# A change to a kernel

A Trainium2 kernel in raw Bass. Each change is traced through the code before it is run; then its result is given, and at the end why.

## The inputs

From the reference program:

~~~python
D_MODEL = 1024
BATCH = 1
SEQ = 256
DEPTH = 2
N_MIXERS = 2
SB_HEADS = 16
SB_HEAD_DIM = D_MODEL // SB_HEADS
SB_BLOCK = 128
RET_HEADS = 4
RET_QK_DIM = D_MODEL // RET_HEADS
RET_V_DIM = 2 * D_MODEL // RET_HEADS
RET_CHUNK = 128
ROPE_BASE = 10000.0
MLP_HIDDEN = 4 * D_MODEL
RMS_EPS = 1e-6
GN_EPS = 1e-6
N_SB_LAYERS = (DEPTH + N_MIXERS - 1) // N_MIXERS
N_RET_LAYERS = DEPTH // N_MIXERS
F32 = jnp.float32
DEPTH_2 = 1
N_META = 16
BLOCK = 128
PAD = BLOCK - N_META
EPS = 1e-6
NEG_INF = -1e30
H_A = 8
DK_A = 128
DV_A = 128
CONV_K = 4
CHUNK = 64
H_B = 8
DH_B = 128
FORGET_BIAS = 2.0
N_KEYS = 128
N_EXPERTS = N_KEYS * N_KEYS
H_P = 8
D_QP = 256
TOPK = 16
PEER_BLOCK = 256
A_QK = H_A * DK_A
A_V = H_A * DV_A
B_W = H_B * DH_B
BRANCH_W = A_V
CONV_CH = 2 * A_QK + A_V
IN_SIZES = (CONV_CH, A_V, H_A, H_A, 3 * B_W, H_B, 2 * D_MODEL)
IN_COLS = 2 * A_QK + 2 * A_V + 2 * H_A + 3 * B_W + H_B + 2 * D_MODEL
_drawn_inputs = setup_inputs
def setup_inputs(seed=0):
    out = dict(first_inputs(seed))
    for name, value in second_inputs(seed + 1).items():
        if name != "x":
            out[name + "_2"] = value
    return out
def setup_inputs(seed=0):
    import zlib
    import numpy as np
    out = dict(_drawn_inputs(seed))
    spreads = {}
    factors = {'norm_mix_2': 4.606,
     'o_norm_a_2': 8.0,
     'q_norm_b_2': 8.0,
     'k_norm_b_2': 8.0,
     'f_bias_2': 4.861,
     'norm_ffn_2': 8.0,
     'peer_wq_2': 4.04,
     'peer_sub_keys_2': 3.98,
     'expert_u_2': 4.446,
     'expert_v_2': 4.003}
    for name, (base, spread) in spreads.items():
        noise = np.random.default_rng([zlib.crc32(name.encode()), seed]).standard_normal(out[name].shape)
        drawn = base * np.exp(spread * noise) if base else spread * noise
        out[name] = jnp.asarray(drawn.astype(out[name].dtype))
    for name, factor in factors.items():
        out[name] = (out[name] * factor).astype(out[name].dtype)
    return out
~~~

## The kernel

This version passes the check below. Parts that the changes do not touch are left out, as marked.

~~~python
from contextlib import ExitStack
import numpy as np
import concourse.bass as bass
from concourse import mybir
F32 = mybir.dt.float32
F32R = mybir.dt.float32r
I32 = mybir.dt.int32
U32 = mybir.dt.uint32
ALU = mybir.AluOpType
ACT = mybir.ActivationFunctionType
AX = mybir.AxisListType.X
P = 128
D = 1024
# ... lines 14 to 16 left out
META = 16
SM = META + S
# ... lines 19 to 21 left out
H2, DH = 8, 128
HG = 4
# ... lines 24 to 38 left out
QUARTER = P // 4
# ... lines 40 to 57 left out
def weight_stream(a):
    w_in = a["w_in_2"][0]
    at = np.cumsum([0, CONV_CH, D, H2, H2, CONV_CH, H2, 2 * D])
    sb, ret = a["w_sb_in"][0], a["w_ret_in"][0]
    parts = [
# ... lines 63 to 75 left out
def pack(arrays):
    where, at = {}, 0
    for name, v in arrays.items():
        where[name] = (v.shape[0], at, v.shape[1])
        at += v.shape[1]
    return np.concatenate([np.pad(v, ((0, P - v.shape[0]), (0, 0))) for v in arrays.values()], 1), where
def shape_constants():
    p, f = np.arange(P)[:, None], np.arange(P)[None, :]
    c = {}
    c["ident"] = (p == f)
    c["ones"] = np.ones((P, P))
    c["from_here"] = (p >= f)
    before = (p < f)
    c["sb_keep"] = np.concatenate([before, np.ones((P, P)), before], 1)
    c["sb_cap"] = np.where(c["sb_keep"] > 0, 0.0, NEG)
    inv = (1.0 / (np.float32(10000.0) ** np.linspace(0, 1, P, dtype=np.float32))).astype(np.float32)
    ang = (np.arange(S, dtype=np.float32)[None, :] * inv[:, None]).astype(np.float32)
    c["cos"], c["sin"] = np.cos(ang), np.sin(ang)
    lg = np.log1p(-np.exp2(-5.0 - np.arange(RET_H)))
    rel = np.concatenate([f - p, f + P - p, f - p], 1).astype(np.float64)
    c["decay"] = np.concatenate([np.where(rel >= 0, np.exp(g * np.maximum(rel, 0)), 0) for g in lg], 1) * RET_QK ** -0.5
    c["earlier"] = (p < f)
    c["not_later"] = (p <= f)
    c["merge"] = np.concatenate([((p >> l) == (f >> l) + 1) & ((p >> l) % 2 == 1)
                                 for l in range(7)], 1)
    c["next"] = (p % 2 == 0) & (f == p + 1)
    c["causal"] = np.concatenate([np.zeros((P, SM - P)), np.where(f <= p, 0.0, NEG)], 1)
# ... lines 103 to 112 stand in the diff
    conv = a["conv_w_2"][0].reshape(CONV_K, CONV_CH // P, P).transpose(2, 1, 0).reshape(P, -1)
    v = {
        "g_mix0": per_partition(a["g_mix"][0]), "g_mix1": per_partition(a["g_mix"][1]),
        "g_mlp0": per_partition(a["g_mlp"][0]), "g_mlp1": per_partition(a["g_mlp"][1]),
# ... lines 117 to 122 left out
    rows = {"g_final": a["g_final"], "g_peer": a["norm_ffn_2"][0]}
    v.update({k: np.broadcast_to(x, (P, D)) for k, x in rows.items()})
    v["keys"] = a["peer_sub_keys_2"][0].transpose(3, 1, 0, 2).reshape(P, -1)
    return {k: np.ascontiguousarray(x) for k, x in v.items()}
# ... lines 127 to 134 left out
class Steps:
    def __init__(self, nc, name):
        self.sem, self.n = nc.alloc_semaphore(name), 0
    def of(self, ins):
        ins.then_inc(self.sem, 1)
# ... lines 140 to 167 left out
ROW_BUFFER, ROW_TURN, ROW_PRIOR = [], [], []
# ... lines 169 to 182 left out
class Program:
    def __init__(self, nc, ins, out, where):
        self.nc, self.ins, self.out, self.where = nc, ins, out, where
# ... lines 186 to 188 left out
    def place(self, name, shape, dt=F32):
        n = 4 * int(np.prod(shape[1:]))
        t = self.nc.alloc_sbuf_tensor_at(name, shape, dt, offset=self.top)
        self.top += (n + 31) // 32 * 32
        self.most = max(self.most, self.top)
        return t
    def place_constants(self, group):
        t = self.place("sb_" + group, [P, self.ins["constants_" + group].shape[1]])
        for name, (rows, at, n) in self.where[group].items():
            self.C[name] = t[0:rows, at:at + n]
        return t
    def memory(self):
        nc = self.nc
        self.top = self.most = (nc.sbuf_base + 63) // 32 * 32
        self.C = {}
        self.psum = nc.alloc_psum_tensor("banks", [P, 8 * BANK], F32)
        slots = self.top
# ... lines 206 to 208 left out
        after_slots = self.top
        self.h = self.place("h", [P, NT, D])
        after_h = self.top
        self.x = [self.place(n, [P, KD, SM], F32R) for n in ("x_hi", "x_lo")]
        after_x = self.top
# ... lines 214 to 220 left out
        self.final_sum = self.place("final_sum", [P, NT])
        self.mixer_root = self.place("mixer_root", [P, NT])
        self.power = self.place("power", [P, 1])
# ... lines 224 to 230 stand in the diff
        self.junk_v = self.place("junk_v", [P, D])
        self.junk_a = self.place("junk_a", [P, D])
        self.diag_root = [self.place(f"diag_root{t}", [P, P]) for t in range(NT)]
        self.turns = [self.place("root_" + n, [P, S]) for n in ("cos", "sin")]
        stage = self.top
        self.top = stage
# ... lines 237 to 243 left out
        self.top = stage
# ... lines 245 to 247 left out
        mlp_end = self.top
        self.top = stage
        self.ret_g = self.place("ret_g", [P, NT, 2 * D])
        self.ret_v = self.place("ret_v", [P, NT, 2 * D])
        self.ret_qk = self.place("ret_qk", [P, 16, S])
        self.ret_tmp = self.place("ret_tmp", [P, 4, S])
# ... lines 254 to 260 stand in the diff
        self.small = [self.place("small_" + n, [P, KD, SMALL_W], F32R) for n in ("hi", "lo")]
        self.conv_in = self.place("conv_in", [P, 8, CONV_K - 1 + SM])
        self.conv_sq = [self.place(f"conv_sq{j}", [P, H2, SM]) for j in range(2)]
        self.top = max(self.top, mlp_end)
        self.hg = self.place("h_gained", [P, NT, D])
        self.meta_rows = self.place("meta_normed", [META, D])
        self.top = delta
        self.d_wide, self.d_meta = {}, {}
        def matrices(n):
            self.d_wide[n] = self.place(n, [P, 2, HG * P])
            self.d_meta[n] = self.place(n + "m", [META, HG * META])
        for old, new in (("dkb", "dM"), ("dgam", "dB")):
            at = self.top
            matrices(new)
            end, self.top = self.top, at
            if new == "dB":
                self.d_rhs, self.d_vn = self.place("drhs", [P, HG * P]), self.place("dvn", [P, HG * P])
                self.top = at
            kept = self.place(old, [P, HG, SM])
            self.top = max(self.top, end)
            self.d_kb, self.d_gam = (kept, None) if old == "dkb" else (self.d_kb, kept)
        at = self.top
        self.d_states = self.place("dS", [P, 2, HG * P])
        self.top = at
# ... lines 285 to 289 left out
        self.d_ktail = self.place("dkt", [P, 3, HG * P])
        self.d_bv = self.place("dbv", [P, 3, HG * P])
        after_delta = self.top
        self.top = delta
# ... lines 294 to 298 left out
        at = self.top
        self.fa_sq = self.place("fa_sq", [P, 2, H2, SM])
        after_sq, self.top = self.top, at
        self.branch = [[self.place(f"branch_{n}0", [P, KD, S], F32R) for n in ("hi", "lo")]]
        self.top = max(self.top, after_sq, after_delta)
        at = self.top
        self.branch.append([self.place(f"branch_{n}1", [P, KD, SM], F32R) for n in ("hi", "lo")])
        self.top = at
        self.fa_qkv = self.place("fa_qkv", [P, 3 * H2, SM])
        self.y[0], self.y[1] = self.place("gates_a", [P, KD, S]), self.y[0]
        self.top = before_mixer
# ... lines 310 to 316 left out
        self.top = rest
# ... lines 318 to 327 left out
        self.index = self.place("index", [P, UNITS, TOPK], I32)
# ... lines 329 to 333 left out
        self.top = slots
# ... lines 335 to 338 left out
        self.top = after_h
# ... lines 340 to 342 left out
    def signals(self):
# ... lines 344 to 360 left out
        self.st, at = {}, 0
# ... lines 362 to 406 left out
        (self.sb_log, self.sb_kept, self.sb_capped, self.sb_out_hi) = (
            nc.alloc_semaphore("sb_" + n) for n in ("log_made", "kept", "capped", "out_hi"))
# ... lines 409 to 418 left out
        (self.small_hi_made, self.small_lo_made, self.small_done, self.lam_exp_b, self.lam_exp_a, self.lam_y, self.lam_soft,
         self.lam_cum, self.lam_eg, self.lam_tail, self.lam_ready, self.tok_turned, self.tok_ready) = (
            nc.alloc_semaphore(n) for n in (
# ... lines 422 to 432 left out
        self.rows_spread = nc.alloc_semaphore("rows_spread")
# ... lines 434 to 437 left out
        for group in range(2):
# ... lines 439 to 451 left out
        (self.indexed, self.neg_top, self.gate_exp, self.dots, self.gelu, self.coefs, self.diags, self.added, self.final) = (
            nc.alloc_semaphore(n) for n in ("indices", "neg_top", "gate_exp", "dots", "gelu", "coefs", "diagonals", "rows_added",
# ... lines 454 to 456 left out
    def bank(self, b, width=BANK):
        return self.psum[:, b * BANK:b * BANK + width]
    def banks(self, first, n, width=BANK):
# ... lines 460 to 472 left out
    def sync_ahead(self, b):
        j = b - (N_BLOCKS - AHEAD)
        self.sp.dma_start(self.ahead[j][:, :], self.ins["weights"][b]).then_inc(self.ahead_full[j], 16)
# ... lines 476 to 480 left out
    def scalar_split(self, b):
# ... lines 482 to 488 left out
        for p in range(PARTS):
            f = slice(p * n, (p + 1) * n)
            self.act.activation(self.w_hi[b % SLOTS][:, f], raw[:, f], ACT.Copy).then_inc(self.hi_made, 1)
    def vector_split(self, b):
# ... lines 493 to 495 left out
        for p in range(PARTS):
            f = slice(p * n, (p + 1) * n)
            self.dve.wait_ge(self.hi_made, PARTS * b + p + 1)
            self.dve.tensor_tensor(self.w_lo[b % SLOTS][:, f], self.landing(b)[0][:, f], self.w_hi[b % SLOTS][:, f],
                                   ALU.subtract).then_inc(self.lo_made, 1)
    def vector_split_rest(self, b):
        f = slice(BLK // PARTS, BLK)
        self.dve.wait_ge(self.hi_made, PARTS * (b + 1))
        self.dve.tensor_tensor(self.w_lo[b % SLOTS][:, f], self.landing(b)[0][:, f], self.w_hi[b % SLOTS][:, f],
                               ALU.subtract).then_inc(self.lo_made, PARTS)
    def gpsimd_split_first(self, b):
        f = slice(0, BLK // PARTS)
        self.pool.wait_ge(self.hi_made, PARTS * b + 1)
        self.pool.tensor_tensor(self.w_lo[b % SLOTS][:, f], self.landing(b)[0][:, f], self.w_hi[b % SLOTS][:, f],
                                ALU.subtract).then_inc(self.lo_by_pool, 1)
# ... lines 511 to 519 left out
    def tensor_cols(self, name, x, width, turned=None, s0=0, s1=None):
# ... lines 521 to 642 left out
    def scalar_turned(self, name, gain, k0, k1):
        for k in range(k0, k1):
            self.act.wait_ge(self.turned.sem, self.turned.at(name, k + 1))
            self.act.activation(self.x[0][:, k, 0:S], self.turned_bank(name, k), ACT.Copy, scale=gain[:, k:k + 1]).then_inc(self.turned_hi.sem, 1)
    def vector_turned(self, name, gain, k0, k1):
        for k in range(k0, k1):
            self.dve.wait_ge(self.turned_hi.sem, self.turned_hi.at(name, k + 1))
            self.dve.scalar_tensor_tensor(self.x[1][:, k, 0:S], self.turned_bank(name, k), gain[:, k:k + 1], self.x[0][:, k, 0:S], ALU.mult,
                                          ALU.subtract).then_inc(self.turned_lo.sem, 1)
# ... lines 652 to 657 left out
    def scalar_put(self, name, dst, width):
        st = self.st[name]
        for s in range(st.n):
            self.act.wait_ge(self.blocks_read, st.first + s + 1)
            self.scalar_split(st.first + s + SLOTS)
            if s % 2 == 1:
                self.act.activation(dst[:, 2 * s:2 * s + 2, :], self.cols_bank(name, s, width), ACT.Copy).then_inc(self.freed_a.sem, 1)
    def vector_put(self, name, dst, width):
        st = self.st[name]
        for s in range(st.n):
            self.dve.wait_ge(self.blocks_read, st.first + s + 1)
            self.vector_split(st.first + s + SLOTS)
            if s % 2 == 0:
                self.dve.tensor_copy(dst[:, 2 * s:2 * s + 2, :], self.cols_bank(name, s, width)).then_inc(self.freed_v.sem, 1)
# ... lines 672 to 696 left out
    def scalar_diag(self, name, roots):
        self.act.wait_ge(self.rooted.sem, self.rooted.at(name, 2))
        self.act.activation(self.diag_root[1][:, :], self.C["ident"][:, :], ACT.Copy, scale=roots[:, 1:2]).then_inc(self.diag_a.sem, 1)
# ... lines 700 to 821 left out
    def scalar_stick(self):
# ... lines 823 to 826 left out
        act.dma_start(self.t_first[:, :], self.ins["constants_first"]).then_inc(self.first_landed, 16)
# ... lines 828 to 832 left out
        act.activation(self.junk_a[:, 0:S], self.bank(0, S), ACT.Copy, scale=SB_D ** -0.5).then_inc(self.roots_moved.sem, 1)
        qk = self.st["sb_qk"].first
        self.scalar_split(qk + SLOTS)
        for i in range(1, 5):
            c = 2 * (i - 1)
            act.wait_ge(self.blocks_read, qk + 2 * i)
            act.activation(self.sb_qk[:, 8 + c:10 + c, :], self.bank(5).rearrange("p (two n) -> p two n", two=2),
                           ACT.Copy).then_inc(self.sb_put_k, 1)
# ... lines 841 to 858 left out
        act.dma_start(self.t_always[:, :], self.ins["constants_always"]).then_inc(self.always_landed, 16)
        act.dma_start(self.meta[:, :], self.ins["meta"]).then_inc(self.meta_landed, 16)
    def scalar_stick_soft(self, c):
# ... lines 862 to 869 left out
        act.activation(self.sb_z[:, c % 3, :, S:384], z[:, :, S:384], ACT.Copy, scale=self.rstd[:, 1:2]).then_inc(self.attention["moved"].sem, 1)
# ... lines 871 to 877 left out
    def scalar_stick_out(self, c):
        self.act.wait_ge(*self.attended("values", "sb", c + 1))
        self.act.activation(self.sb_o[0][:, c, :], self.bank(2 * (c % 2), S), ACT.Copy).then_inc(self.sb_out_hi, 1)
# ... lines 881 to 936 left out
    def vector_stick_diff(self, c):
# ... lines 938 to 941 left out
        dve.tensor_tensor(self.sb_a[:, b], self.sb_z[:, c % 3], self.banks(2 * b, 2, 384), ALU.subtract).then_inc(self.attention["differences"].sem, 1)
    def vector_stick_out(self, c):
        dve = self.dve
        dve.wait_ge(self.sb_out_hi, c + 1)
        dve.tensor_tensor(self.sb_o[1][:, c, :], self.bank(2 * (c % 2), S), self.sb_o[0][:, c, :], ALU.subtract).then_inc(self.attention["outputs"].sem, 1)
# ... lines 947 to 984 left out
    def vector_mlp(self, i):
# ... lines 986 to 988 left out
        for s in range(st.n):
# ... lines 990 to 994 left out
            dve.tensor_tensor(self.mlp[1][:, 2 * s:2 * s + 2, :], self.mlp_sq[:, s % 2], self.mlp[0][:, 2 * s:2 * s + 2, :],
                              ALU.subtract).then_inc(self.cols_done_v.sem, 1)
# ... lines 997 to 1092 left out
    def scalar_retention(self):
# ... lines 1094 to 1097 left out
        for hd in range(RET_H):
            for gate, dst, func, put in ((0, self.ret_v, ACT.Copy, self.ret_v_put), (1, self.ret_g, ACT.Silu, self.ret_g_put)):
# ... lines 1100 to 1103 left out
                for t in range(NT):
                    act.activation(dst[:, t, self.head_columns(hd)], self.bank(4 + 2 * gate + t), func,
                                   scale=self.rstd[:, t:t + 1]).then_inc(put, 1)
# ... lines 1107 to 1115 left out
    def scalar_retention_turned(self, hd):
        for i in range(2):
            self.act.wait_ge(self.turned.sem, self.turned.at("ret_out", 2 * hd + i + 1))
            self.act.activation(self.ret_o[0][:, 4 * hd + 2 * i:4 * hd + 2 * i + 2, :],
                                self.bank(2 + i).rearrange("p (two n) -> p two n", two=2), ACT.Copy).then_inc(self.turned_hi.sem, 1)
    def vector_rotate(self, key, pair):
# ... lines 1122 to 1136 left out
        dve.tensor_tensor(x0, x0, w0, ALU.subtract).then_inc(self.ret_rotated, 1)
# ... lines 1138 to 1199 left out
    def vector_retention_turned(self, hd):
        for i in range(2):
            at = slice(4 * hd + 2 * i, 4 * hd + 2 * i + 2)
            self.dve.wait_ge(self.turned_hi.sem, self.turned_hi.at("ret_out", 2 * hd + i + 1))
            self.dve.tensor_tensor(self.ret_o[1][:, at, :], self.bank(2 + i).rearrange("p (two n) -> p two n", two=2),
                                   self.ret_o[0][:, at, :], ALU.subtract).then_inc(self.turned_lo.sem, 1)
# ... lines 1206 to 1214 left out
    def vector_meta(self):
        dve = self.dve
        dve.wait_ge(self.meta_landed, 16)
        dve.tensor_tensor_reduce(self.meta_rows[:, :], self.meta[:, :], self.meta[:, :], 1.0, 0.0, ALU.mult, ALU.add,
                                 self.stat[0:META, 2:3]).then_inc(self.squared_v.sem, 1)
    def gpsimd_meta(self):
# ... lines 1221 to 1224 left out
        pool.tensor_tensor(self.rstd[0:META, 2:3], r[0:META, 6:7], self.power[0:META, :], ALU.pow).then_inc(self.rooted.sem, 1)
    def vector_last_rows(self):
        dve, st = self.dve, self.st["mlp_down1"]
        dve.wait_ge(self.rooted.sem, self.rooted.at("meta", 1))
        dve.tensor_scalar(self.meta_rows[:, :], self.meta[:, :], self.rstd[0:META, 2:3], None, ALU.mult).then_inc(self.meta_normed, 1)
        for u in range(2):
            for kb in range(8):
# ... lines 1232 to 1245 left out
                if (u, kb) == (1, 4):
                    dve.wait_ge(self.turned.sem, self.turned.at("mixer", 1))
                    dve.tensor_tensor(self.meta_scaled(), self.bank(0, KD * META).rearrange("p (k n) -> p k n", k=KD),
                                      self.C["g_mixer"][:, :, None].to_broadcast([P, KD, META]), ALU.mult).then_inc(self.pieces_scaled, 1)
# ... lines 1250 to 1260 left out
    def scalar_last_rows(self):
# ... lines 1262 to 1265 left out
        act.activation(self.x[0][:, :, 0:META], self.meta_scaled(), ACT.Copy).then_inc(self.turned_hi.sem, 1)
# ... lines 1267 to 1278 left out
        act.activation(self.small[0][:, :, :], self.C["small"].rearrange("p (k n) -> p k n", k=KD), ACT.Copy).then_inc(self.small_hi_made, 1)
        self.scalar_split(st.first + st.n - 1 + SLOTS)
    def gpsimd_between(self):
        pool = self.pool
        for name, roots, sums, made in (("mixer", self.mixer_root, self.mixer_sum, self.mixer_sums), ("final", self.rstd, self.final_sum, self.final_sums)):
            pool.wait_ge(made, 1)
# ... lines 1285 to 1312 left out
    def scalar_mixer_norm(self):
        self.act.wait_ge(self.turned.sem, self.turned.at("mixer", 4))
        self.act.activation(self.junk_a[:, 0:S], self.bank(2, S), ACT.Copy).then_inc(self.roots_moved.sem, 1)
        for k in range(KD):
            self.act.wait_ge(self.pieces_scaled, k + 2)
            self.act.activation(self.x[0][:, k, META:SM], self.piece_scaled(k), ACT.Copy).then_inc(self.turned_hi.sem, 1)
    def vector_mixer_norm(self):
        dve = self.dve
        dve.wait_ge(self.turned_hi.sem, self.turned_hi.at("mixer", 1))
        dve.tensor_tensor(self.x[1][:, :, 0:META], self.meta_scaled(), self.x[0][:, :, 0:META], ALU.subtract).then_inc(self.turned_lo.sem, 1)
        dve.wait_ge(self.small_hi_made, 1)
        dve.tensor_tensor(self.small[1][:, :, :], self.C["small"].rearrange("p (k n) -> p k n", k=KD), self.small[0][:, :, :],
                          ALU.subtract).then_inc(self.small_lo_made, 1)
        dve.wait_ge(self.turned_lo.sem, self.turned_lo.at("mixer", 1))
        dve.wait_ge(self.roots_moved.sem, self.roots_moved.at("mixer", 1))
        for k in range(KD + 1):
# ... lines 1329 to 1333 left out
            if k:
                dve.wait_ge(self.turned_hi.sem, self.turned_hi.at("mixer", k + 1))
                dve.tensor_tensor(self.x[1][:, k - 1, META:SM], self.piece_scaled(k - 1), self.x[0][:, k - 1, META:SM],
                                  ALU.subtract).then_inc(self.turned_lo.sem, 1)
        self.vector_split(self.st["mlp_down1"].first + self.st["mlp_down1"].n - 1 + SLOTS)
        for t in range(NT):
# ... lines 1340 to 1354 stand in the diff
        pe = self.pe
        pe.wait_ge(self.small_lo_made, 1)
        for k in range(KD):
            mm = self.product(self.bank(6, SM)[0:SMALL_W, :], [y[:, k, :] for y in self.small], [y[:, k, :] for y in self.x],
                              k == 0, k == KD - 1)
        mm.then_inc(self.small_done, 1)
    def scalar_lam(self, i):
        act, row = self.act, self.row
        if i == 0:
            act.preload_act_table_set(LN_EXP)
            act.wait_ge(self.small_done, 1)
            act.activation(row("u"), self.small_rows(0), ACT.Exp, scale=-1.0).then_inc(self.lam_exp_b, 1)
            act.activation(self.stat[0:H2, 0:1], self.C["a_log"][:, :], ACT.Exp).then_inc(self.lam_exp_a, 1)
        elif i == 2:
            act.wait_ge(self.lam_cum, 1)
            act.activation(row("eG"), row("G"), ACT.Exp).then_inc(self.lam_eg, 1)
            for c, n in TILES:
                act.activation(row("tail")[:, c:c + n], row("G")[:, c:c + n], ACT.Exp, scale=-1.0,
                               bias=row("G")[:, c + n - 1:c + n]).then_inc(self.lam_tail, 1)
        else:
# ... lines 1375 to 1377 left out
            act.activation(row("t"), row("t"), ACT.Ln, bias=1.0).then_inc(self.lam_soft, 1)
    def vector_lam(self, i):
        dve, C, row, step = self.dve, self.C, self.row, self.v_step
# ... lines 1381 to 1390 left out
        elif i == 1:
            dve.wait_ge(self.lam_soft, 1)
# ... lines 1393 to 1397 left out
                scan = dve.tensor_tensor_scan(row("G")[:, c:c + n], ones[:, 0:n], row("g")[:, c:c + n], 0.0, ALU.mult, ALU.add)
# ... lines 1399 to 1407 left out
            step.of(dve.scalar_tensor_tensor(row("nbe"), row("beta"), -1.0, row("eG"), ALU.mult, ALU.mult))
        else:
            dve.wait_ge(self.lam_soft, 2)
# ... lines 1411 to 1413 left out
            dve.tensor_tensor_scan(row("ncum"), row("u"), row("t"), 0.0, ALU.mult, ALU.add).then_inc(self.lam_ready, 1)
    def tensor_token_columns(self):
        pe, ps = self.pe, self.bank(6)
        pe.wait_ge(self.lam_ready, 1)
# ... lines 1418 to 1423 left out
    def vector_token_columns(self):
        dve, ps, w = self.dve, self.bank(6), 4 * H2
        dve.wait_ge(self.tok_turned, 1)
        dve.tensor_copy(self.tok[0:META, 0:w], ps[0:META, 0:w]).then_inc(self.tok_ready, 1)
        dve.tensor_copy(self.tok[:, w:3 * w], ps[:, w:3 * w]).then_inc(self.tok_ready, 1)
    def token_scalar(self, t, j, h):
        o = (4 * t + j) * H2 + h
        return self.tok[0:TILES[t][1], o:o + 1]
# ... lines 1432 to 1439 left out
    def scalar_roots(self, stage, squares, c, width, scale):
        act = self.act
        act.wait_ge(self.rms_sums.sem, self.rms_sums.at(stage, c + 1))
        act.activation(squares, self.banks(2 * (c % 3), 2, width), ACT.Ln, bias=self.C["eps"][:, 0:1], scale=scale).then_inc(self.rms_read.sem, 1)
        act.wait_ge(self.rms_read.sem, self.rms_read.at(stage, c + 1))
        act.activation(squares, squares, ACT.Exp, scale=-0.5).then_inc(self.rms_ready.sem, 1)
    def tensor_conv(self):
# ... lines 1447 to 1464 left out
        for c in range(8):
# ... lines 1466 to 1470 left out
            self.tensor_sums(self.conv_squares(c), c, SM)
# ... lines 1472 to 1474 left out
    def scalar_conv(self):
# ... lines 1476 to 1479 left out
        for s in range(st.n):
# ... lines 1481 to 1485 left out
            act.activation(self.conv_in[:, at:at + 2, pad:], self.conv_bank(s), ACT.Copy)
            for sub in range(2):
                j = 2 * s + sub
                moved = act.activation(self.conv_out[:, j, :], self.conv_bank(s)[:, sub, :], ACT.Copy, scale=w[:, j, pad:pad + 1])
            moved.then_inc(self.freed_a.sem, 1)
# ... lines 1491 to 1497 stand in the diff
        for c in range(8):
            self.scalar_roots("conv", self.conv_squares(c), c, SM, 1.0)
            if c in (2, 5):
# ... lines 1501 to 1510 left out
    def vector_conv(self):
        dve, pad, st, step = self.dve, CONV_K - 1, self.st["conv"], self.v_step
        w = self.C["conv"].rearrange("p (c k) -> p c k", k=CONV_K)
        for s in range(st.n):
# ... lines 1515 to 1517 left out
            for tap in range(pad):
                for sub in range(2):
                    j = 2 * s + sub
                    x, out, wt = self.conv_in[:, 2 * (s % 4) + sub, tap:tap + SM], self.conv_out[:, j, :], w[:, j, tap:tap + 1]
                    if tap:
                        dve.wait_ge(step.sem, value[sub])
                    ins = dve.scalar_tensor_tensor(out, x, wt, out, ALU.mult, ALU.add)
                    if tap == pad - 1 and sub:
                        ins.then_inc(self.cols_done_v.sem, 1)
                    else:
                        step.of(ins)
                    value[sub] = step.n
            dve.wait_ge(step.sem, step.n)
            if s < 4:
# ... lines 1532 to 1537 stand in the diff
            dve.scalar_tensor_tensor(x, x, 1.0 if c // 4 else DH ** -0.5, self.conv_squares(c), ALU.mult, ALU.mult).then_inc(self.rms_scaled.sem, 1)
        for i in CONV_FILLS:
            self.vector_fill(i)
    def of(self, name, t):
        x = self.d_meta[name][:, :] if t == 0 else self.d_wide[name][:, t - 1, :]
        return x.rearrange("p (h n) -> p h n", h=HG)
    def each(self, constant, n, at=0):
# ... lines 1545 to 1557 left out
    def level_count(self, lvl, t):
        return sum(len(self.active(l)) for l in range(1, lvl)) + self.active(lvl).index(t) + 1
# ... lines 1560 to 1565 left out
    def tensor_fill(self, i):
        pe = self.pe
        name, s, sub, b = self.fill(i)
        x, width = ([y[:, :, META:SM] for y in self.x], S)
        if name == "fa_qkv":
            x, width = self.x, SM
# ... lines 1572 to 1582 left out
    def scalar_fill(self, i):
# ... lines 1584 to 1587 left out
        if name == "fa_qkv":
            act.activation(self.fa_qkv[:, c, :], self.bank(FILL_BANK, SM), ACT.Copy).then_inc(self.fill_moved, 1)
        elif name == "delta_z":
            act.activation(self.spent(0)[:, c // HG, c % HG, :], self.bank(FILL_BANK, S), ACT.Silu).then_inc(self.fill_moved, 1)
        else:
            act.activation(self.y[c // KD][:, c % KD, :], self.bank(FILL_BANK, S), ACT.Copy if c // KD else ACT.Sigmoid).then_inc(self.fill_moved, 1)
# ... lines 1594 to 1600 left out
        if (group, point) in FILL_AT:
# ... lines 1602 to 1606 left out
    def tensor_delta(self, group):
        pe, C, d = self.pe, self.C, self.d
        q, k, v = self.group_qkv(group)
        def wait(name, n):
            pe.wait_ge(d[name].sem, d[name].at(group, n))
# ... lines 1612 to 1624 stand in the diff
        if group == 0:
            pe.wait_ge(self.conv_silu, self.st["conv"].n)
        for t, (c, n) in enumerate(TILES):
            tile = slice(c, c + n)
# ... lines 1629 to 1687 left out
        H = [slice(hh * P, (hh + 1) * P) for hh in range(HG)]
        for t, (c, n) in enumerate(TILES):
# ... lines 1690 to 1692 left out
            if t:
                ks = self.bank(0)
# ... lines 1695 to 1697 left out
                mm.then_inc(d["ks"].sem, 1)
# ... lines 1699 to 1707 left out
            if t < 2:
                ps = self.bank(2)
                for hh in range(HG):
                    mm = pe.matmul(ps[:, H[hh]], self.d_ktail[0:n, t, H[hh]], self.d_vn[0:n, H[hh]], start=True, stop=True)
                mm.then_inc(d["sp"].sem, 1)
            if t:
                po, xc = self.bank(3 + t), slice(c - META, c - META + n)
                for hh in range(HG):
                    pe.matmul(po[:, H[hh]], St[:, H[hh]], self.d_qe[:, hh, xc], start=True, stop=False)
                    mm = pe.matmul(po[:, H[hh]], self.d_vn[:, H[hh]], self.d_attn[:, t - 1, H[hh]], start=False, stop=True)
                mm.then_inc(d["po"].sem, 1)
        fill(25)
    def level_bank(self, t, j):
        if t == 0:
            return self.bank(6)[0:META, 2 * HG * META * (j > 0) + HG * META * (j == 2):]
        return self.bank(3 * (t - 1) + j)
    def scalar_delta(self, group):
# ... lines 1725 to 1731 left out
        fill(1)
        fill(2)
        for t, (c, n) in enumerate(TILES):
# ... lines 1735 to 1742 stand in the diff
            act.activation(self.of("dA", t), self.bank(4 + t)[0:n, 0:HG * n].rearrange("p (h n) -> p h n", h=HG),
                           ACT.Copy).then_inc(d["A"].sem, 1)
        fill(6)
        fill(7)
        for lvl in range(1, 7):
            for t in self.active(lvl):
                n, i, whole = TILES[t][1], self.level_count(lvl, t), self.whole(lvl, t)
                rows, cols = (P // 2, P // 2) if whole else (n, n)
                act.wait_ge(d["M"].sem, d["M"].at(group, i))
                act.activation(self.of("dM", t)[0:rows, :, 0:n // 2],
                               self.level_bank(t, 0)[0:rows, 0:HG * n // 2].rearrange("p (h n) -> p h n", h=HG), ACT.Copy)
                act.activation(self.of("dT", t)[0:rows, :, 0:cols],
                               self.level_bank(t, 1)[0:rows, 0:HG * cols].rearrange("p (h n) -> p h n", h=HG),
                               ACT.Copy).then_inc(d["M1"].sem, 1)
            fill(6 + 2 * lvl)
            fill(7 + 2 * lvl)
        for t, (c, n) in enumerate(TILES):
# ... lines 1760 to 1764 left out
            act.activation(self.d_vn[0:n, :], self.bank(1)[0:n, :], ACT.Copy).then_inc(d["vn"].sem, 1)
            fill(20 + 2 * t)
        fill(25)
    def vector_delta(self, group):
# ... lines 1769 to 1774 left out
            self.fill_point(self.vector_fill, group, point)
        rows = self.banks(0, HG, SM)
        wait("rows", 1)
# ... lines 1778 to 1784 stand in the diff
        fill(0)
        wait("rows", 2)
        dve.tensor_tensor(self.d_kb[:, :, :], k, rows, ALU.mult).then_inc(d["rows_used"].sem, 1)
        fill(1)
        wait("rows", 3)
        for t, (c, n) in enumerate(TILES):
            step.of(dve.tensor_copy(last[:, :, t:t + 1], rows[:, :, c + n - 1:c + n]))
        dve.tensor_tensor(self.d_qe[:, :, :], q[:, :, META:SM], rows[:, :, META:SM], ALU.mult).then_inc(d["rows_used"].sem, 1)
        fill(2)
        dve.wait_ge(step.sem, step.n)
        for t, (c, n) in enumerate(TILES):
            tile = slice(c, c + n)
# ... lines 1797 to 1818 left out
            dve.tensor_tensor(self.of("dTT", t), self.each("ident", n), self.of("dTT", t), ALU.subtract).then_inc(d["T0"].sem, 1)
        fill(6)
        fill(7)
        for lvl in range(1, 7):
            fill(6 + 2 * lvl)
            for t in self.active(lvl):
# ... lines 1825 to 1830 left out
                dve.tensor_tensor(tt, tt, pzt, ALU.subtract).then_inc(d["T"].sem, 1)
            fill(7 + 2 * lvl)
        H = [slice(hh * P, (hh + 1) * P) for hh in range(HG)]
        for t, (c, n) in enumerate(TILES):
            St, new = self.d_states[:, 1 - t % 2, :], self.d_states[:, t % 2, :]
            if t:
                ks = self.bank(0)
# ... lines 1838 to 1844 stand in the diff
            ps = self.bank(2)
            if t == 0:
                wait("sp", 1)
                dve.tensor_copy(new, ps).then_inc(d["state"].sem, 1)
                fill(20)
                continue
            if t == 1:
                wait("sp", 2)
                wait("state", 1)
                for hh in range(HG):
                    x = dve.scalar_tensor_tensor(new[:, H[hh]], St[:, H[hh]], last[:, hh, t:t + 1], ps[:, H[hh]], ALU.mult, ALU.add)
                x.then_inc(d["state"].sem, 1)
            po, xc = self.bank(3 + t), slice(c - META, c - META + n)
# ... lines 1858 to 1884 left out
        pe, C = self.pe, self.C
# ... lines 1886 to 1905 left out
    def scalar_outs(self):
# ... lines 1907 to 1913 left out
        for c in range(12):
            squares, width = self.out_squares(c)
# ... lines 1916 to 1921 left out
    def scalar_branch_hi(self, c):
        heads = slice(2 * c, 2 * c + 2)
        self.act.wait_ge(self.rms_scaled.sem, self.rms_scaled.at("outs", 8 + c + 1))
        self.act.activation(self.branch[0][0][:, heads, :], self.delta_outputs()[:, heads, :], ACT.Copy).then_inc(self.branch_hi, 1)
    def vector_branch_lo(self, c):
        heads = slice(2 * c, 2 * c + 2)
        self.dve.wait_ge(self.branch_hi, c + 1)
        self.dve.tensor_tensor(self.branch[0][1][:, heads, :], self.delta_outputs()[:, heads, :], self.branch[0][0][:, heads, :],
                               ALU.subtract).then_inc(self.branch_lo, 1)
    def vector_outs(self):
        dve, C, ws = self.dve, self.C, self.stat[:, 0:1]
# ... lines 1933 to 1962 left out
    def tensor_forgetting(self):
        pe, C = self.pe, self.C
        q, k = self.fa_qkv[:, 0:H2, :], self.fa_qkv[:, H2:2 * H2, :]
        for i in range(H2 + 2):
            if i < H2:
                if i == 0:
                    pe.wait_ge(self.rms_read.sem, self.rms_read.at("outs", 12))
                    pe.wait_ge(self.rms_scaled.sem, self.rms_scaled.at("outs", 8))
                if i >= 2:
                    pe.wait_ge(*self.attended("shifted", "fa", i - 1))
                for t in range(NT):
# ... lines 1974 to 1980 stand in the diff
                pe.wait_ge(*self.attended("weights", "fa", h + 1))
                if h:
                    pe.wait_ge(*self.attended("outputs", "fa", h))
# ... lines 1984 to 2003 left out
    def fa_scores(self, h, t):
        return self.bank(2 * (h % 2) + t, META + P * (t + 1))
    def fa_values(self, t, tiles):
        return self.bank(6)[:, t * P:(t + tiles) * P]
    def scalar_forgetting(self):
        act, fs = self.act, self.fa_stat
        for i in range(H2 + 3):
# ... lines 2011 to 2017 left out
            if h >= 0:
                act.wait_ge(*self.attended("outputs", "fa", h + 1))
                act.activation(self.branch[1][0][:, h, 0:S], self.spent(1)[:, h // HG, h % HG, :], ACT.Copy).then_inc(self.branch_hi, 1)
# ... lines 2021 to 2032 left out
    def vector_forgetting(self):
        dve, C, step, fs = self.dve, self.C, self.v_step, self.fa_stat
        for i in range(H2 + 3):
# ... lines 2036 to 2072 left out
            if h >= 0:
                dve.wait_ge(self.branch_hi, 4 + h + 1)
                dve.tensor_tensor(self.branch[1][1][:, h, 0:S], self.spent(1)[:, h // HG, h % HG, :], self.branch[1][0][:, h, 0:S],
                                  ALU.subtract).then_inc(self.branch_lo, 1)
# ... lines 2077 to 2082 left out
    def scalar_merge(self):
        act, st = self.act, self.st["branch_b"]
        act.activation(self.y[1][:, :, :], self.y[1][:, :, :], ACT.Sigmoid).then_inc(self.gates_b, 1)
        for s in range(st.n):
            self.scalar_split(st.first + s + SLOTS)
            act.wait_ge(self.merged, s + 1)
            if s == 0:
                act.dma_start(self.t_peer[:, :], self.ins["constants_peer"]).then_inc(self.peer_landed, 16)
            act.activation(self.branch[0][0][:, 2 * s:2 * s + 2, :], self.y[0][:, 2 * s:2 * s + 2, :], ACT.Copy).then_inc(self.merged_hi, 1)
        self.scalar_rows("mix_out", "peer", self.C["g_peer_cols"])
    def vector_merge(self):
# ... lines 2094 to 2097 left out
        for s in range(st.n):
# ... lines 2099 to 2105 left out
            dve.tensor_tensor(self.branch[0][1][:, at, :], y[0][:, at, :], self.branch[0][0][:, at, :],
                              ALU.subtract).then_inc(self.cols_done_v.sem, 1)
# ... lines 2108 to 2172 left out
    def scalar_experts(self):
        act, st = self.act, self.st["queries"]
        self.scalar_squares("peer", self.tokens[:, 1, :])
        def scored(s):
            act.wait_ge(self.keyed, s + 1)
            for t in range(NT):
                act.wait_ge(self.rooted.sem, self.rooted.at("peer", t + 1))
                act.activation(self.scores[:, t, s * 2 * KEYS:(s + 1) * 2 * KEYS], self.bank(SCORE_BANK[s])[:, t * 2 * KEYS:(t + 1) * 2 * KEYS],
                               ACT.Copy, scale=self.rstd[:, t:t + 1]).then_inc(self.scored, 1)
        for s in range(st.n):
            act.wait_ge(self.blocks_read, st.first + s + 1)
            act.activation(self.queries[:, s % 2, 1, :], self.query_bank(s, 1), ACT.Copy).then_inc(self.freed_a.sem, 1)
# ... lines 2185 to 2205 left out
    def scalar_group(self, u, g, k0, k1):
# ... lines 2207 to 2210 left out
        for k in range(k0, k1):
# ... lines 2212 to 2214 left out
            act.activation(self.diag[:, k, :], self.C["ident"][:, :], ACT.Copy, scale=self.coef[:, u, k:k + 1]).then_inc(self.diags, 1)
# ... lines 2216 to 2308 left out
    def vector_dots(self, u, k0, k1):
        dve, t = self.dve, u % NT
        for k in range(k0, k1):
            n = u * TOPK + k
            rows = self.uv[ROW_BUFFER[n]][:, 0:D]
# ... lines 2314 to 2325 left out
    def gpsimd_experts(self):
# ... lines 2327 to 2331 left out
        for u in range(UNITS):
            pool.wait_ge(self.indexed, u + 1)
            for k in range(TOPK):
# ... lines 2335 to 2341 left out
                pool.indirect_dma_start(self.uv[ROW_BUFFER[n]][:, :], None, self.ins["expert_uv"],
                                        bass.IndirectOffsetOnAxis(ap=self.index[:, u, k:k + 1], axis=0)).then_inc(self.uv_in[ROW_BUFFER[n]], 16)
    def sync_program(self):
        sp = self.sp
        sp.dma_start(self.h[:, :, :], self.ins["x"].rearrange("o (t p) d -> p (o t) d", p=P)).then_inc(self.x_landed, 16)
        self.sync_blocks()
        rows = self.out.rearrange("o (t p) d -> t p (o d)", p=P)
        for t in range(NT):
            for half in range(2):
                f = slice(half * BANK, (half + 1) * BANK)
                sp.wait_ge(self.final, 2 * t + half + 1)
                sp.dma_start(rows[t][:, f], self.h[:, t, f]).then_inc(self.stored, 16)
# ... lines 2354 to 2364 left out
        for group in range(2):
# ... lines 2366 to 2370 left out
    def scalar_program(self):
        act = self.act
        act.dma_start(self.t_now[:, :], self.ins["constants_now"]).then_inc(self.now_landed, 16)
# ... lines 2374 to 2385 left out
        for group in range(2):
# ... lines 2387 to 2408 left out
        for group in range(2):
# ... lines 2410 to 2415 left out
    def gpsimd_program(self):
        pool = self.pool
        pool.memset(self.power[:, :], -0.5).then_inc(self.power_set, 1)
        pool.wait_ge(self.power_set, 1)
        self.gpsimd_stick()
# ... lines 2421 to 2426 stand in the diff
    def build(self):
        self.sync_program()
        self.tensor_program()
        self.scalar_program()
        self.vector_program()
        self.gpsimd_program()
def program(nc, ins, out, where):
    with nc.allow_non_contiguous_dma(reason="layouts"):
        Program(nc, ins, out, where).build()
def host_arrays(a):
    weights, small = weight_stream(a)
    arrays = {"x": a["x"], "meta": a["meta_tokens_2"], "weights": weights,
              "expert_uv": np.concatenate([a["expert_u_2"][0], a["expert_v_2"][0]], 1)}
    every = {**shape_constants(), **vectors(a), "small": small}
    groups = {"now": AT_ONCE, "first": FIRST_BLOCK, "peer": PEER_ONLY}
    groups["always"] = [n for n in every if n not in AT_ONCE + FIRST_BLOCK + PEER_ONLY]
    where = {}
    for group, names in groups.items():
        arrays["constants_" + group], where[group] = pack({n: every[n] for n in names})
    return {name: np.ascontiguousarray(v) for name, v in arrays.items()}, where
def kernel(**inputs):
    import concourse.bacc as bacc
    from concourse.bass_utils import run_bass_kernel_spmd
    arrays, where = host_arrays({k: np.asarray(v) for k, v in inputs.items()})
    nc = bacc.Bacc("TRN2", target_bir_lowering=False, num_devices=1)
    ins = {name: nc.dram_tensor(name, v.shape, mybir.dt.from_np(v.dtype), kind="ExternalInput").ap()
# ... lines 2453 to 2457 left out
~~~

## The check

Each version is built for the chip and then run in the instruction-level simulator with its race detector on. The run must end, and the outputs must be finite and agree with the reference within bounds. A version can fail by a data race, a semaphore race, a deadlock, NaN or inf, wrong values, a read of memory that it has not written, or a refusal by the build. The simulator fills memory that was never written with NaN and refuses most reads of bytes that still belong to an earlier tile.

## Change 1, to the kernel above

~~~diff
--- before.py
+++ after.py
@@ -103,10 +103,8 @@
     head = np.zeros((P, H2 * P))
     for h in range(H2):
         head[h, h * P:(h + 1) * P] = 1.0
+    c["pick"] = np.concatenate([head[:H2], head[:H2]])
     c["eps"] = np.full((P, 1), EPS)
-    c["pick"] = np.zeros((3 * QUARTER + H2, H2 * P))
-    for j in range(4):
-        c["pick"][j * QUARTER:j * QUARTER + H2] = head[:H2]
     c["iota"] = np.broadcast_to(np.arange(TOPK), (P, TOPK))
     return {k: np.ascontiguousarray(v, dtype=np.float32) for k, v in c.items()}
 def vectors(a):
@@ -224,7 +222,10 @@
         self.ret_stat = self.place("ret_stat", [P, NT * RET_H, 12])
         self.t_now = self.place_constants("now")
         before_mixer = self.top
+        always = self.top
         self.t_always = self.place_constants("always")
+        rows, at, n = self.where["always"]["pick"]
+        self.pick = nc.alloc_sbuf_tensor_at("pick", [P, n], F32R, offset=always + 4 * at)[0:rows, :]
         after_always = self.top
         self.meta = self.place("meta_rows", [META, D])
         self.t_first = self.place_constants("first")
@@ -254,7 +255,10 @@
         self.ret_sc = self.place("ret_scores", [P, 2, 384])
         self.ret_o = [self.place("ret_" + n, [P, 2 * KD, S], F32R) for n in ("hi", "lo")]
         self.top = after_always
-        self.lam = self.place("lam", [P, 10, SM])
+        self.lam = self.place("lam", [P, 6, SM])
+        parts = self.top
+        self.lam_temp = self.place("lam_temp", [P, 4, SM])
+        self.lam_parts = nc.alloc_sbuf_tensor_at("lam_parts", [P, 4, SM], F32R, offset=parts)
         self.tok = self.place("tok", [P, 12 * H2])
         self.conv_out = self.place("conv_out", [P, CONV_CH // P, SM])
         delta = self.top
@@ -1340,15 +1344,25 @@
             dve.wait_ge(self.rooted.sem, self.rooted.at("final", t + 1))
             dve.tensor_scalar(self.h[:, t, :], self.hg[:, t, :], self.rstd[:, t:t + 1], None, ALU.mult).then_inc(self.h_normed, 1)
     def row(self, name):
-        return self.lam[0:H2, self.LAM.index(name), :]
-    LAM = ("beta", "G", "nbe", "tail", "eG", "ncum", "y", "t", "u", "g")
-    def scalar_spread(self):
-        self.act.wait_ge(self.lam_ready, 1)
-        for j in range(1, 4):
-            self.act.dma_start(self.lam[j * QUARTER:j * QUARTER + H2, 0:6, :], self.lam[0:H2, 0:6, :]).then_inc(self.rows_spread, 16)
-    def tensor_pick(self, out, name, h, quarter, width, start=True):
-        at = slice(quarter * QUARTER, quarter * QUARTER + H2)
-        return self.pe.matmul(out, self.C["pick"][at, h * P:(h + 1) * P], self.lam[at, self.LAM.index(name), 0:width], start=start, stop=True)
+        at = self.LAM.index(name)
+        return self.lam[0:H2, at, :] if at < 6 else self.lam_temp[0:H2, at - 6, :]
+    LAM = ("nbe", "tail", "beta", "G", "eG", "ncum", "y", "t", "u", "g")
+    PICKED = slice(2, 6)
+    def scalar_lam_hi(self):
+        act = self.act
+        act.wait_ge(self.lam_ready, 1)
+        act.activation(self.lam_parts[0:H2, :, :], self.lam[0:H2, self.PICKED, :], ACT.Copy).then_inc(self.lam_soft, 1)
+        act.activation(self.pick, self.C["pick"], ACT.Copy).then_inc(self.lam_soft, 1)
+    def vector_lam_lo(self):
+        self.dve.wait_ge(self.lam_soft, 4)
+        self.dve.tensor_tensor(self.lam_parts[QUARTER:QUARTER + H2, :, :], self.lam[0:H2, self.PICKED, :],
+                               self.lam_parts[0:H2, :, :], ALU.subtract).then_inc(self.lam_ready, 1)
+    def gpsimd_spread(self):
+        self.pool.wait_ge(self.lam_ready, 2)
+        self.pool.dma_start(self.lam_parts[H2:2 * H2, :, :], self.lam_parts[QUARTER:QUARTER + H2, :, :]).then_inc(self.rows_spread, 16)
+    def tensor_pick(self, out, name, h, width, start=True):
+        return self.pe.matmul(out, self.pick[:, h * P:(h + 1) * P], self.lam_parts[0:2 * H2, self.LAM.index(name) - self.PICKED.start, 0:width],
+                              start=start, stop=True)
     def small_rows(self, g):
         return self.bank(6, SM)[32 * g:32 * g + H2, :]
     def tensor_small(self):
@@ -1491,7 +1505,7 @@
             if s < 4:
                 self.scalar_lam(s)
             elif s == 5:
-                self.scalar_spread()
+                self.scalar_lam_hi()
             for old in behind.get(s, ()):
                 self.scalar_conv_silu(old)
         act.preload_act_table_set(LN_EXP)
@@ -1532,6 +1546,8 @@
                 self.vector_lam(s)
             elif s == 5:
                 self.vector_token_columns()
+            elif s == 6:
+                self.vector_lam_lo()
         for c in range(8):
             x = self.conv_out[:, 2 * c:2 * c + 2, :]
             dve.wait_ge(self.rms_ready.sem, self.rms_ready.at("conv", c + 1))
@@ -1612,13 +1628,13 @@
         def fill(point):
             self.fill_point(self.tensor_fill, group, point)
         if group == 0:
-            pe.wait_ge(self.rows_spread, 16 * 3)
+            pe.wait_ge(self.rows_spread, 16)
         for j, name in enumerate(("G", "beta", "eG")):
             if j:
                 wait("rows_used", j)
             for hh in range(HG):
                 h = group * HG + hh
-                mm = self.tensor_pick(self.bank(hh, SM), name, h, hh, SM)
+                mm = self.tensor_pick(self.bank(hh, SM), name, h, SM)
             mm.then_inc(d["rows"].sem, 1)
             fill(j)
         wait("rows_used", 3)
@@ -1735,8 +1751,8 @@
             act.wait_ge(d["turn"].sem, d["turn"].at(group, t + 1))
             for hh in range(HG):
                 h, f = group * HG + hh, slice(hh * P, (hh + 1) * P)
-                act.activation(self.d_ktail[0:n, t, f], self.bank(2)[0:n, f], ACT.Copy, scale=self.token_scalar(t, 3, h))
-                made = act.activation(self.d_bv[0:n, t, f], self.bank(3)[0:n, f], ACT.Copy, scale=self.token_scalar(t, 0, h))
+                act.activation(self.d_ktail[0:n, t, f], self.bank(2)[0:n, f], ACT.Copy, scale=self.token_scalar(t, 1, h))
+                made = act.activation(self.d_bv[0:n, t, f], self.bank(3)[0:n, f], ACT.Copy, scale=self.token_scalar(t, 2, h))
             made.then_inc(d["turn_used"].sem, 1)
             fill(3 + t)
             act.wait_ge(d["back"].sem, d["back"].at(group, t + 1))
@@ -1778,7 +1794,7 @@
         for t, (c, n) in enumerate(TILES):
             for hh in range(HG):
                 g = dve.tensor_scalar(self.d_gam[0:n, hh, c:c + n], self.bank(hh)[0:n, c:c + n],
-                                      self.token_scalar(t, 1, group * HG + hh), 0.0, ALU.subtract, ALU.min)
+                                      self.token_scalar(t, 3, group * HG + hh), 0.0, ALU.subtract, ALU.min)
                 if (t, hh) != (2, HG - 1):
                     step.of(g)
         g.then_inc(d["rows_used"].sem, 1)
@@ -1838,7 +1854,7 @@
                 wait("ks", t)
                 wait("turn_used", 3)
                 for hh in range(HG):
-                    x = dve.scalar_tensor_tensor(self.d_rhs[:, H[hh]], ks[:, H[hh]], self.token_scalar(t, 2, group * HG + hh),
+                    x = dve.scalar_tensor_tensor(self.d_rhs[:, H[hh]], ks[:, H[hh]], self.token_scalar(t, 0, group * HG + hh),
                                                  self.d_bv[:, t, H[hh]], ALU.mult, ALU.add)
                 x.then_inc(d["rhs"].sem, 1)
                 fill(19 + 2 * t)
@@ -1974,7 +1990,7 @@
                     w = META + P * (t + 1)
                     pe.matmul(self.fa_scores(i, t), q[:, i, META + t * P:META + (t + 1) * P], k[:, i, 0:w], start=True, stop=False)
                 for t in range(NT):
-                    mm = self.tensor_pick(self.fa_scores(i, t), "ncum", i, t, META + P * (t + 1), start=False)
+                    mm = self.tensor_pick(self.fa_scores(i, t), "ncum", i, META + P * (t + 1), start=False)
                 mm.then_inc(self.attention["scores"].sem, 1)
             h = i - 2
             if h >= 0:
@@ -2421,6 +2437,7 @@
         self.gpsimd_retention()
         self.gpsimd_meta()
         self.gpsimd_between()
+        self.gpsimd_spread()
         for group in range(2):
             self.gpsimd_delta(group)
         self.gpsimd_experts()
~~~

### Trace

1. The diff, hunk by hunk.
- `shape_constants`: `pick` shrinks from 104 rows to 16 (two copies of `head[:H2]`) and moves ahead of `eps`.
- `memory`: new F32R tensor `pick`, [128, 1024], over the bytes of the constant inside `sb_always`.
- `memory`: `lam` becomes [128, 6, 272]; new `lam_temp` [128, 4, 272]; new F32R `lam_parts` at the same offset as `lam_temp`.
- `row`, `LAM`, `PICKED`: new order; `scalar_spread` replaced by `scalar_lam_hi`, `vector_lam_lo`, `gpsimd_spread`; semaphores `lam_soft`, `lam_ready`, `rows_spread`; `tensor_pick` contracts over 16 partitions from partition 0.
- `scalar_conv` s == 5 calls `scalar_lam_hi`; `vector_conv` s == 6 calls `vector_lam_lo`.
- `tensor_delta`: waits `rows_spread` 16; no quarter argument.
- `scalar_delta`, `vector_delta`: `token_scalar` indices renumbered.
- `tensor_forgetting`: no quarter argument.
- `gpsimd_program`: `gpsimd_spread()` after `gpsimd_between()`.

2. Space and offsets. `lam` plus `lam_temp` is 6 + 4 = 10 rows of 272 floats: 6528 + 4352 = 10880 bytes, as before, both multiples of 32. `pick` keeps 1024 columns, so the packed width is unchanged. Its offset `always + 4 * at` is a multiple of 4, the element size. Nothing grows.

3. Renumbering. Old order: beta 0, G 1, nbe 2, tail 3. New: nbe 0, tail 1, beta 2, G 3. `d_ktail` 3 → 1 (tail), `d_bv` 0 → 2 (beta), `d_gam` 1 → 3 (G), `d_rhs` 2 → 0 (nbe). All four match. The body of `tensor_token_columns` is left out. `PICKED` is beta, G, eG, ncum; `index - 2` gives 0, 1, 2, 3, covering the names "G", "beta", "eG", "ncum" passed to `tensor_pick`.

4. Values of the pick. Rows 0–7 of `lam_parts` hold hi, rows 8–15 hold lo. `pick` has a 1 in row h and row 8 + h for the columns of head h, so the product is hi + lo, the original row. Numerically this step is sound.

5. Who writes the bytes under the new names? `lam_parts[0:8]`: `scalar_lam_hi`, all 4 × 272 columns. `lam_parts[32:40]`: `vector_lam_lo`. `lam_parts[8:16]`: the Pool DMA. `pick[0:16]`: the second activation, which reads `self.C["pick"]` under `sb_always` and writes the same bytes in place. The old readers of `self.C["pick"]` were in `tensor_pick` alone, as far as printed. `lam_temp` readers come before: the last printed one is the scan `row("ncum"), row("u"), row("t")`, which carries `then_inc(self.lam_ready, 1)`, and `scalar_lam_hi` opens with `act.wait_ge(self.lam_ready, 1)`. Every read of a new name follows a write under it.

6. Does the hi write overtake ScalarE's own use of `lam_temp`? The last is `act.activation(row("t"), row("t"), ACT.Ln, ...)` raising `lam_soft` to 2. VectorE waits for 2 before the scan, and the scan raises `lam_ready`, which closes the chain.

7. Count of `lam_soft`. The `else` branch of `scalar_lam` runs at s = 1 and s = 3: values 1 and 2, agreeing with `dve.wait_ge(self.lam_soft, 1)` and `(…, 2)`. The two new activations give 3 and 4. All increments come from ScalarE, and 4 is the total, so `wait_ge(self.lam_soft, 4)` is met only with both copies complete. The waits at 1 and 2 precede the scan, which precedes increments 3 and 4.

8. Count of `lam_ready`. The scan gives 1, `vector_lam_lo` gives 2. Pool waits for 2, the total. ScalarE's wait for 1 comes before its `lam_soft` increments, hence before increment 2. TensorE's `pe.wait_ge(self.lam_ready, 1)` in `tensor_token_columns` is followed by `tok_turned`, which VectorE waits on at s == 5, ahead of s == 6. So that wait too is passed before the second increment can happen. No ambiguous wait.

9. `rows_spread`. One DMA, increment 16, wait 16. TensorE thereby follows the DMA, `vector_lam_lo`, and both ScalarE copies, `pick` included. `tensor_forgetting` comes later on the same queue. The removed `scalar_spread` carried only the `lam_ready` wait, which `scalar_lam_hi` keeps.

10. A cycle? VectorE at s == 6 waits for ScalarE's s == 5, which waits for VectorE's s == 3. VectorE's work at s = 6 reads `conv_out` chunks 12 and 13, written by ScalarE at its s = 6, after `scalar_lam_hi`, so the new wait adds no backward edge. Pool reaches `gpsimd_spread` after `gpsimd_between`, whose `rooted` "final" results VectorE consumes in `vector_mixer_norm`. `gpsimd_delta` is left out; it follows the DMA issue and is not waited on by `vector_conv` in any printed line. No cycle appears.

11. Legality of `vector_lam_lo`. Inputs `lam[0:8]` and `lam_parts[0:8]` both start at partition 0, so the Trainium skill's "VectorE: DVE Perf Modes" refusal for inputs with different start partitions does not bite. The output starts at partition 32, a quadrant start, 8 partitions wide. A mixed F32 and F32R subtraction into F32R has the same operand types as `vector_split`. The skill does not state a rule for an output in another quadrant beyond the instruction being held.

12. Legality of the DMA. Source and destination are both F32R. The Trainium skill's "DMA: Bandwidth & Descriptors" says a float32r source is read as float32, so a float32r destination always casts, and that casting needs the GpSimd queue. `self.pool.dma_start` is that queue. Partitions come from dim 0 on both sides, 8 partitions by 1088 contiguous elements; ranges 32–39 and 8–15 are disjoint.

13. PSUM, delta rows. Is the loss of quarters a bank conflict? Each `hh` = 0..3 still writes its own bank `hh`, now from one row tile; the conflict concerns different row tiles on one bank. In `tensor_forgetting`, i = 0: the 128-row score matmuls write banks 0 and 1 with `start=True`; the picks add with `start=False` at widths 144 and 272, the same columns. At i = 7 the banks are 2 and 3. Before, t = 1 used row tile 32; now both use row tile 0, with 16 rows. The Trainium skill's "TensorE: Matmul & The Clock Gate" states that matmuls start and end in program order, so the add follows the product.

14. Matmul operands. Both are F32R and start at partition 0; stationary [16, 128], moving [16, w] with w = 272 or 144, both even, output 128 partitions within one bank. An F32R matmul now joins an accumulation group opened by F32 matmuls. Flags are per instruction; the skill does not say more about mixing dtypes in a group, or about F32R with 16 rows, so this stays a residual risk.

15. Weighing. No printed line yields a race, an ambiguous wait, a cycle or an unwritten read, and the indices agree. The riskiest new access is the overwrite of `lam_temp` through `lam_parts`, closed by `act.wait_ge(self.lam_ready, 1)`; next is TensorE's read of `pick` and rows 8–15, closed by `pe.wait_ge(self.rows_spread, 16)`. Remaining doubt lies with a build refusal of the F32R operands of steps 11 and 14, or the omitted transposes. The forecast is a pass.

Verdict before the run: it passes the check (chance of passing: 69 in 100).

### Result

The version passed the check. It also gave the right result on a Trainium2 chip.

## Why change 1 passed

A near version read memory that it had not written, or went out of bounds:

~~~text
RuntimeError: Attempt to read data for sbuf tensor lam_99 (id: 56) accessed memory that's potentially conflicting with
  - lam_parts_100 (line 261, 
~~~

From that version to this one (the hunks that bear on the fault; 5 others are left out):

~~~diff
--- before.py
+++ after.py
@@ -257,7 +256,8 @@
         self.ret_o = [self.place("ret_" + n, [P, 2 * KD, S], F32R) for n in ("hi", "lo")]
         self.top = after_always
-        lam = self.top
-        self.lam = self.place("lam", [P, len(self.LAM), SM])
-        self.lam_parts = nc.alloc_sbuf_tensor_at("lam_parts", [P, len(self.LAM), SM], F32R, offset=lam)
+        self.lam = self.place("lam", [P, 6, SM])
+        parts = self.top
+        self.lam_temp = self.place("lam_temp", [P, 4, SM])
+        self.lam_parts = nc.alloc_sbuf_tensor_at("lam_parts", [P, 4, SM], F32R, offset=parts)
         self.tok = self.place("tok", [P, 12 * H2])
         self.conv_out = self.place("conv_out", [P, CONV_CH // P, SM])
@@ -1345,21 +1345,23 @@
             dve.tensor_scalar(self.h[:, t, :], self.hg[:, t, :], self.rstd[:, t:t + 1], None, ALU.mult).then_inc(self.h_normed, 1)
     def row(self, name):
-        return self.lam[0:H2, self.LAM.index(name), :]
+        at = self.LAM.index(name)
+        return self.lam[0:H2, at, :] if at < 6 else self.lam_temp[0:H2, at - 6, :]
     LAM = ("nbe", "tail", "beta", "G", "eG", "ncum", "y", "t", "u", "g")
-    PICKED, PARTS_AT = slice(2, 6), slice(6, 10)
+    PICKED = slice(2, 6)
     def scalar_lam_hi(self):
-        self.act.wait_ge(self.lam_ready, 1)
-        self.act.activation(self.lam_parts[0:H2, self.PARTS_AT, :], self.lam[0:H2, self.PICKED, :], ACT.Copy).then_inc(self.rows_spread, 1)
+        act = self.act
+        act.wait_ge(self.lam_ready, 1)
+        act.activation(self.lam_parts[0:H2, :, :], self.lam[0:H2, self.PICKED, :], ACT.Copy).then_inc(self.lam_soft, 1)
+        act.activation(self.pick, self.C["pick"], ACT.Copy).then_inc(self.lam_soft, 1)
     def vector_lam_lo(self):
-        self.dve.wait_ge(self.rows_spread, 1)
-        self.dve.tensor_tensor(self.lam_parts[QUARTER:QUARTER + H2, self.PARTS_AT, :], self.lam[0:H2, self.PICKED, :],
-                               self.lam_parts[0:H2, self.PARTS_AT, :], ALU.subtract).then_inc(self.rows_spread, 1)
-    def scalar_spread(self):
-        self.act.wait_ge(self.rows_spread, 2)
-        self.act.dma_start(self.lam[H2:2 * H2, self.PARTS_AT, :],
-                           self.lam[QUARTER:QUARTER + H2, self.PARTS_AT, :]).then_inc(self.rows_spread, 16)
+        self.dve.wait_ge(self.lam_soft, 4)
+        self.dve.tensor_tensor(self.lam_parts[QUARTER:QUARTER + H2, :, :], self.lam[0:H2, self.PICKED, :],
+                               self.lam_parts[0:H2, :, :], ALU.subtract).then_inc(self.lam_ready, 1)
+    def gpsimd_spread(self):
+        self.pool.wait_ge(self.lam_ready, 2)
+        self.pool.dma_start(self.lam_parts[H2:2 * H2, :, :], self.lam_parts[QUARTER:QUARTER + H2, :, :]).then_inc(self.rows_spread, 16)
     def tensor_pick(self, out, name, h, width, start=True):
-        at = self.LAM.index(name) - self.PICKED.start + self.PARTS_AT.start
-        return self.pe.matmul(out, self.pick[0:2 * H2, h * P:(h + 1) * P], self.lam_parts[0:2 * H2, at, 0:width], start=start, stop=True)
+        return self.pe.matmul(out, self.pick[:, h * P:(h + 1) * P], self.lam_parts[0:2 * H2, self.LAM.index(name) - self.PICKED.start, 0:width],
+                              start=start, stop=True)
     def small_rows(self, g):
         return self.bank(6, SM)[32 * g:32 * g + H2, :]
~~~

The riskiest place is `lam_parts`, a second tensor over bytes that already have a name. The rule comes from the checker and its message: most reads, under one name, of bytes last written under another are refused.

In the near version `lam_parts` lay over all of `lam` (`offset=lam`). `vector_lam_lo` wrote `lam_parts[QUARTER:QUARTER + H2, self.PARTS_AT, :]`, and `scalar_spread` then read the same bytes as `self.lam[QUARTER:QUARTER + H2, self.PARTS_AT, :]`. The message reports a read of `lam_99` in conflict with `lam_parts_100`. It names no instruction; this DMA is likely the read.

This version keeps one name per use. `gpsimd_spread` reads and writes `self.lam_parts` on both sides, and `tensor_pick` reads rows 0–15 under that name. An F32R destination needs the GpSimd queue: the Trainium skill's "DMA: Bandwidth & Descriptors" says such a DMA always casts, and only that queue casts. With `offset=parts` the alias covers only `lam_temp`, so `lam[0:H2, self.PICKED, :]` shares no bytes with it. The last printed read of `lam_temp` is the scan that raises `lam_ready`, and `act.wait_ge(self.lam_ready, 1)` holds the overwrite behind it.

The near version stopped in the simulator; on the chip it is not run.

The trace in hindsight. Step 5 decided it: every read under `lam_parts` and `pick` follows a write under that name; steps 9 and 12 close the DMA. Several rested on left-out lines: step 3 (order of the transposes), step 5 (unprinted readers of `pick`), step 8 (where `tok_turned` is raised), step 10 (VectorE's wait at s = 6, `gpsimd_delta`), step 11 (dtypes of the operands of `vector_split`). The F32 dtype of `fa_qkv` in step 14 is printed: it is the default of `place`. The build accepted the F32R operands doubted in steps 11 and 14. The passed check and the chip run both show that the 16-row F32R pick, added into a group opened by the score matmuls, gives right values.

To carry over. When a change lays a second tensor over the same SBUF bytes to get another dtype, check every read, both sides of each DMA included, against the name under which those bytes were last written. Also find the wait that holds the first write under the new name behind the last read under the old one.
